# A change to a kernel

A Trainium2 kernel in raw Bass. Each change is traced through the code before it is run; then its result is given, and at the end why.

## The inputs

From the reference program:

~~~python
D_MODEL = 1024
BATCH = 1
SEQ = 1024
DEPTH = 1
MLA_HEADS = 8
MLA_NOPE = 64
MLA_ROPE = 32
MLA_V = 64
MLA_Q_RANK = 256
MLA_KV_RANK = 128
ROPE_THETA = 10000.0
DIFF_HEADS = 4
DIFF_HEAD_DIM = 64
DIFF_V = 2 * DIFF_HEAD_DIM
T5_BUCKETS = 32
T5_MAX_DIST = 128
N_EXPERTS = 32
TOP_K = 4
D_EXPERT = 1024
SWIGLU_LIMIT = 7.0
SWIGLU_ALPHA = 1.702
Q_BLOCK = 128
EXPERT_BLOCK = 128
NORM_EPS = 1e-5
NEG_INF = -1e30
OFF_KV = MLA_Q_RANK
OFF_DQ = OFF_KV + MLA_KV_RANK + MLA_ROPE
OFF_DK = OFF_DQ + DIFF_HEADS * 2 * DIFF_HEAD_DIM
OFF_DV = OFF_DK + DIFF_HEADS * 2 * DIFF_HEAD_DIM
OFF_GATE = OFF_DV + DIFF_HEADS * DIFF_V
IN_TOTAL = OFF_GATE + 2 * D_MODEL
IN_SPLITS = (OFF_KV, OFF_DQ, OFF_DK, OFF_DV, OFF_GATE)
kernel_name = "hybrid_mla_diffattn_t5_moe"
_drawn_inputs = setup_inputs
def setup_inputs(seed: int = 0) -> dict:
    key = jax.random.key(seed)
    ks = jax.random.split(key, 24)
    f32 = jnp.float32
    def nrm(k, shape, scale):
        return jax.random.normal(k, shape, f32) * scale
    mla_q_out = MLA_HEADS * (MLA_NOPE + MLA_ROPE)
    mla_kv_out = MLA_HEADS * (MLA_NOPE + MLA_V)
    x = jax.random.normal(ks[0], (BATCH, SEQ, D_MODEL), f32)
    offset = jax.random.randint(ks[1], (BATCH, 1), 0, 4096, dtype=jnp.int32)
    positions = (offset + jnp.arange(SEQ, dtype=jnp.int32)[None, :]).astype(jnp.int32)
    return {
        "x": x,
        "positions": positions,
        "norm_mix": 1.0 + nrm(ks[2], (DEPTH, D_MODEL), 0.02),
        "w_in": nrm(ks[3], (DEPTH, D_MODEL, IN_TOTAL), D_MODEL ** -0.5),
        "mla_q_norm": 1.0 + nrm(ks[4], (DEPTH, MLA_Q_RANK), 0.02),
        "w_q_b": nrm(ks[5], (DEPTH, MLA_Q_RANK, mla_q_out), MLA_Q_RANK ** -0.5),
        "mla_kv_norm": 1.0 + nrm(ks[6], (DEPTH, MLA_KV_RANK), 0.02),
        "w_kv_b": nrm(ks[7], (DEPTH, MLA_KV_RANK, mla_kv_out), MLA_KV_RANK ** -0.5),
        "diff_lambda": nrm(ks[8], (DEPTH, 4, DIFF_HEAD_DIM), 0.1),
        "diff_subln": 1.0 + nrm(ks[9], (DEPTH, DIFF_V), 0.02),
        "rel_bias": nrm(ks[10], (T5_BUCKETS, DIFF_HEADS), 0.5),
        "w_up_mla": nrm(ks[11], (DEPTH, MLA_HEADS * MLA_V, D_MODEL), (MLA_HEADS * MLA_V) ** -0.5),
        "w_up_diff": nrm(ks[12], (DEPTH, DIFF_HEADS * DIFF_V, D_MODEL), (DIFF_HEADS * DIFF_V) ** -0.5),
        "w_out": nrm(ks[13], (DEPTH, D_MODEL, D_MODEL), D_MODEL ** -0.5),
        "norm_ffn": 1.0 + nrm(ks[14], (DEPTH, D_MODEL), 0.02),
        "w_router": nrm(ks[15], (DEPTH, D_MODEL, N_EXPERTS), D_MODEL ** -0.5),
        "b_router": nrm(ks[16], (DEPTH, N_EXPERTS), 0.01),
        "w1": nrm(ks[17], (DEPTH, N_EXPERTS, D_MODEL, 2 * D_EXPERT), D_MODEL ** -0.5),
        "b1": nrm(ks[18], (DEPTH, N_EXPERTS, 2 * D_EXPERT), 0.02),
        "w2": nrm(ks[19], (DEPTH, N_EXPERTS, D_EXPERT, D_MODEL), D_EXPERT ** -0.5),
        "b2": nrm(ks[20], (DEPTH, N_EXPERTS, D_MODEL), 0.02),
        "norm_final": 1.0 + nrm(ks[21], (D_MODEL,), 0.02),
    }
def setup_inputs(seed=0):
    import zlib
    import numpy as np
    out = dict(_drawn_inputs(seed))
    spreads = {}
    factors = {'mla_q_norm': 4.626,
     'mla_kv_norm': 4.683,
     'b1': 16.43,
     'b2': 18.856,
     'norm_final': 20.755,
     'diff_subln': 16.491,
     'b_router': 3.928,
     'norm_ffn': 4.101}
    for name, (base, spread) in spreads.items():
        noise = np.random.default_rng([zlib.crc32(name.encode()), seed]).standard_normal(out[name].shape)
        drawn = base * np.exp(spread * noise) if base else spread * noise
        out[name] = __import__('jax').numpy.asarray(drawn.astype(out[name].dtype))
    for name, factor in factors.items():
        out[name] = (out[name] * factor).astype(out[name].dtype)
    return out
~~~

## The kernel

This version passes the check below. Parts that the changes do not touch are left out, as marked.

~~~python
from contextlib import ExitStack
import numpy as np
import concourse.bass as bass
from concourse import mybir
F32 = mybir.dt.float32
I32 = mybir.dt.int32
U32 = mybir.dt.uint32
ALU = mybir.AluOpType
ACT = mybir.ActivationFunctionType
AX = mybir.AxisListType.X
P = 128
SEQ = 1024
D = 1024
KT = D // P
TT = SEQ // P
HALF = 512
# ... lines 17 to 21 left out
DIFF_HEADS, DIFF_DIM, DIFF_V = 4, 64, 128
LAMBDA_INIT = 0.8 - 0.6
BUCKETS, MAX_DIST = 32, 128
MLA_SCALE = float(HEAD_QK) ** -0.5
DIFF_SCALE = float(DIFF_DIM) ** -0.5
# ... lines 27 to 30 left out
OFF_DV = OFF_DK + DIFF_HEADS * 2 * DIFF_DIM
OFF_GATE = OFF_DV + DIFF_HEADS * DIFF_V
EXPERTS, TOP_K, D_EXP = 32, 4, 1024
FT = D_EXP // P
# ... lines 35 to 40 stand in the diff
TK = TT * TOP_K
CODE, MOST = 2048, 1000
DUMMY = SEQ
ROWS = SEQ + JOB
# ... lines 45 to 47 left out
R = 16384
# ... lines 49 to 66 left out
ORDER = 10240
XG, B1_T, ACT_T, XT, EG, YG = 0, 2048, 2560, 4608, 6656, 40960
# ... lines 69 to 94 left out
class Since:
    def __init__(self, sem, count):
        self.sem, self.count = sem, count
class Chain:
    def __init__(self, eng, sem, base=0):
        self.eng, self.sem, self.n = eng, sem, base
    def step(self, ins):
        ins.then_inc(self.sem, 1)
        self.n += 1
        self.eng.wait_ge(self.sem, self.n)
# ... lines 105 to 109 left out
def parts(g, scope, n, rows=8):
    g.parts = [scope.enter_context(g.nc.sbuf_tensor(f"parts{s}_{g.generation}", [P, rows * SEQ], mybir.dt.float32r)) for s in range(n)]
    g.generation += 1
def setup(nc, ctx):
# ... lines 114 to 116 left out
    g.sem = lambda name: ctx.enter_context(nc.semaphore(name))
# ... lines 118 to 121 left out
    g.before = g.sb("before", [P, P])
# ... lines 123 to 136 left out
    g.entries, g.rows = g.sb("entries", [P, (JOBS + 2) * 2 * JH]), g.sb("rows", [P, 2 * JH], I32)
# ... lines 138 to 149 left out
def at(g, off, n):
    for tensor, start in zip(g.arena, SEGMENTS):
        if start <= off and off + n <= start + tensor.shape[1]:
            return tensor[:, off - start:off - start + n]
    raise ValueError("a region lies across segments of the arena")
def tiled(g, off, a, n):
    return at(g, off, a * n).rearrange("p (a n) -> p a n", a=a)
def bank(g, b, n=1):
    return g.banks[:, b * HALF:(b + n) * HALF]
DV_EARLY = 3
def stage_front(g, io):
# ... lines 161 to 172 left out
        g.sem(n) for n in ("projected", "lat_out", "lat_sq", "lat_sum", "lat_root", "lat_done"))
    row_made, row_out, row_moved, row_flipped, bias_made, bias_masked = (
        g.sem(n) for n in ("row_made", "row_out", "row_moved", "row_flipped", "bias_made", "bias_masked"))
    g.row_made, g.row_out = row_made, row_out
    value_made, value_out, angles, trig, steps = (
        g.sem(n) for n in ("value_made", "value_out", "angles", "trig", "latent_steps"))
# ... lines 179 to 185 left out
    rows = g.rope
# ... lines 187 to 196 left out
    with nc.Block() as block:
# ... lines 198 to 243 left out
        def _(act):
            act.dma_start(g.gain_mix[:, :], io.norm_mix.rearrange("a (k p) -> (a p) k", p=P)).then_inc(gains_in, 16)
            act.wait_ge(filled, 6)
            for t in range(TT):
# ... lines 248 to 250 left out
                nc.scalar.activation(root8[:, t:t + 1], total[:, t:t + 1], ACT.Sqrt,
                                     scale=1.0 / D, bias=g.eps[:, 0:1]).then_inc(norm_known, 1)
# ... lines 253 to 259 left out
            nc.scalar.activation(root[:, 0:SEQ], bank(g, 0, 2), ACT.Sqrt, scale=1.0 / Q_RANK, bias=g.eps[:, 0:1]).then_inc(lat_root, 1)
            nc.scalar.activation(root[:, SEQ:], bank(g, 2, 2), ACT.Sqrt, scale=1.0 / KV_RANK, bias=g.eps[:, 0:1]).then_inc(lat_root, 1)
            act.wait_ge(angles, 1)
            nc.scalar.activation(at(g, SIN, SEQ), arg_sin, ACT.Sin, scale=rows[:, 1:2]).then_inc(trig, 1)
            nc.scalar.activation(at(g, COS, SEQ), arg_cos, ACT.Sin).then_inc(trig, 1)
        @block.tensor
        def _(pe):
# ... lines 267 to 289 left out
            nc.tensor.matmul(bank(g, 2)[0:DIFF_HEADS, 0:383], rel, onehot, start=True, stop=True).then_inc(row_made, 1)
# ... lines 291 to 328 left out
        def _(dve):
# ... lines 330 to 369 left out
            dve.wait_ge(row_made, 1)
            nc.vector.tensor_copy(by_distance, bank(g, 2)[0:DIFF_HEADS, 0:383]).then_inc(row_out, 1)
            for m in range(3):
# ... lines 373 to 377 left out
                if m == 1:
                    argument(0.25, arg_cos)
                    dve.sem_inc(angles, 1)
# ... lines 381 to 401 left out
            for h in range(DIFF_HEADS):
                nc.vector.tensor_scalar(bias_t[:, h, :], bank(g, 4 + h % 2)[:, (h // 2) * 256:(h // 2) * 256 + 256],
                                        bias_far[:, h:h + 1], None, ALU.subtract).then_inc(bias_made, 1)
# ... lines 405 to 431 left out
def move_pair_biases(g, io, pool):
# ... lines 433 to 437 left out
    with pool.Fori(0, TT) as i:
        for n in range(1 + DIFF_HEADS):
            pool.wait_ge(g.general_steps, GENERAL_STEPS * i + (3 + 2 + n * (1 + 2 * (BUCKETS - 1))))
            pool.sem_inc(g.carried, 1)
            pool.dma_start(io.pair_bias[n, bass.ds(i * P, P), :], v.acc if n else v.mask).then_inc(g.general_dma, 16)
            pool.wait_ge(g.general_dma, GENERAL_OUT * i + (GENERAL_IN + 16 * (n + 1)))
            pool.sem_inc(g.carried, 1)
# ... lines 445 to 453 left out
        chain = Chain(dve, g.general_steps, GENERAL_STEPS * i + first.n)
# ... lines 455 to 471 left out
        for to, step, col, n in ((0, NOPE, 0, NOPE), (2 * NOPE, ROPE, NOPE, ROPE),
                                 (2 * NOPE + 2 * ROPE, ROPE, NOPE + half, half),
                                 (2 * NOPE + 2 * ROPE + half, ROPE, NOPE, half)):
# ... lines 475 to 502 left out
def stage_mla(g, io):
# ... lines 504 to 506 left out
        g.sem(n) for n in ("side_made", "side_taken", "q_rotated", "rot_steps"))
# ... lines 508 to 526 left out
    with nc.Block() as block:
# ... lines 528 to 535 left out
        def _(pool):
            def bring_masks(general):
# ... lines 538 to 541 left out
                with pool.Fori(0, MLA_HEADS // 2) as hp:
                    for u in range(UNITS):
                        pool.wait_ge(scored, UNITS * hp + (u + 1))
                        pool.sem_inc(g.carried, 1)
                        pool.dma_start(mask[:, u % 2, :], io.pair_bias[0, (u % TT) * P:(u % TT + 1) * P, :]).then_inc(g.general_dma, 16)
                        pool.wait_ge(g.general_dma, MLA_MASKS_IN + 16 * (UNITS * hp + (u + 1)))
                        pool.sem_inc(g.carried, 1)
            either(g, pool, bring_masks)
        @block.tensor
        def _(pe):
            def attend(general):
# ... lines 553 to 556 left out
                def side(n, k):
# ... lines 558 to 563 left out
                    cols = slice(half * HALF, (half + 1) * HALF)
# ... lines 565 to 628 left out
        def _(dve):
# ... lines 630 to 634 left out
            def attend(general):
# ... lines 636 to 638 left out
                def side(n):
# ... lines 640 to 642 left out
                    cols = slice(half * HALF, (half + 1) * HALF)
# ... lines 644 to 690 left out
        def _(act):
            def attend(general):
                end, late_before = key_range(general)
                def side(n):
# ... lines 695 to 701 left out
                    cols = slice(half * HALF, (half + 1) * HALF)
# ... lines 703 to 772 left out
def stage_diff(g, io):
# ... lines 774 to 784 left out
    first, second = slice(0, DIFF_DIM), slice(DIFF_DIM, P)
# ... lines 786 to 790 left out
    with nc.Block() as block:
# ... lines 792 to 812 left out
        def _(pe):
            def attend(general):
# ... lines 815 to 826 left out
                def score(u, c):
# ... lines 828 to 832 left out
                    cols = slice(i * P, (i + 1) * P)
# ... lines 834 to 883 left out
        def _(dve):
# ... lines 885 to 891 left out
            nc.vector.tensor_scalar(g.lam[:, 5:6], g.lam[:, 4:5], -LAMBDA_INIT, None, ALU.add).then_inc(lam_steps, 1)
            dve.wait_ge(lam_steps, 3)
            nc.vector.tensor_copy(g.lam[:, 6:7], g.lam[:, 5:6]).then_inc(y_out, 2)
            def attend(general):
                end, late_before = key_range(general)
                ahead, fill, done = unit_plan(general)
                def low(n):
                    h, kind, c = unit_of(n, general)
                    cols, src = slice(c * HALF, (c + 1) * HALF), unit_bank(n, general)
                    dve.wait_ge(hi_made, n + 1)
                    if kind == KEY:
                        k0, k1 = k_c[h % 2]
                        nc.vector.tensor_tensor(k_low[h % 2][0][first, cols], src[first], k0[first, cols], ALU.subtract)
                        nc.vector.tensor_tensor(k_low[h % 2][1][second, cols], src[second], k1[second, cols], ALU.subtract).then_inc(lo_made, 1)
                    else:
                        nc.vector.scalar_tensor_tensor(out=q_c[0][second, cols], in0=src[first], scalar=DIFF_SCALE, in1=q_c[0][first, cols],
                                                       op0=ALU.mult, op1=ALU.subtract)
                        nc.vector.scalar_tensor_tensor(out=q_c[1][first, cols], in0=src[second], scalar=DIFF_SCALE, in1=q_c[1][second, cols],
                                                       op0=ALU.mult, op1=ALU.subtract).then_inc(lo_made, 1)
                def row_max(u):
                    h, i = divmod(u, TT)
                    keys, near = (end(i) + 1) * P, 0 if general else max(0, i - 1) * P
                    for c in range(2):
# ... lines 915 to 917 left out
                        if general:
                            dve.wait_ge(g.general_dma, DIFF_BIASES_IN + 16 * (u + 1))
                            nc.vector.tensor_tensor(sc, sc, pair_bias[:, i % 2, :], ALU.add).then_inc(biased, 1)
                        else:
                            nc.vector.tensor_tensor(sc[:, near:keys], sc[:, near:keys],
                                                    bias_t[:, h, 2 * P - (keys - near):2 * P], ALU.add).then_inc(biased, 1)
                        dve.wait_ge(biased, s + 1)
                        nc.vector.reduce_max(neg_max[:, s % HALVES:s % HALVES + 1], sc[:, 0:keys], AX, negate=True).then_inc(max_known, 1)
                def combine(u):
# ... lines 927 to 934 left out
                    nc.vector.scalar_tensor_tensor(out=prob[:, s, 0:keys], in0=prob[:, s + 1, 0:keys], scalar=share[:, i:i + 1],
                                                   in1=prob[:, s, 0:keys], op0=ALU.mult, op1=ALU.add).then_inc(combined, 1)
# ... lines 937 to 967 left out
        def _(act):
            nc.scalar.activation(g.lam[:, 2:4], g.lam[:, 0:2], ACT.Exp).then_inc(lam_steps, 1)
            def attend(general):
                end, late_before = key_range(general)
                ahead, fill, done = unit_plan(general)
                def high(n):
                    h, kind, c = unit_of(n, general)
                    cols, src = slice(c * HALF, (c + 1) * HALF), unit_bank(n, general)
# ... lines 976 to 998 left out
                def copy_early(u):
                    keys = min(HALF, (end(u % TT) + 1) * P)
                    act.wait_ge(turned0, u + 1)
                    nc.scalar.activation(prob_t[:, u % 2, 0:keys], bank(g, 4)[:, 0:keys], ACT.Copy).then_inc(pt_act, 1)
# ... lines 1003 to 1023 left out
def stage_merge(g, io):
# ... lines 1025 to 1040 left out
    with nc.Block() as block:
        @block.sync
        def _(sp):
# ... lines 1044 to 1053 left out
            sp.dma_start(at(g, W_OUT, OUT_FIRST * D).rearrange("p (k n) -> p k n", n=D), out_weights(io)[:, 0:OUT_FIRST, :]).then_inc(g.w_out_in[0], 16)
        @block.tensor
        def _(pe):
# ... lines 1057 to 1068 left out
            pe.sem_inc(made, 2)
            with pe.Fori(0, KT // 2) as i:
                for s in range(2):
                    pe.wait_ge(w_tile[s], 64 * i + 64)
                    for h in range(2):
                        n = 4 * i + 2 * s + h
                        pe.wait_ge(merged, n + 1)
                        cols = slice(h * HALF, (h + 1) * HALF)
# ... lines 1077 to 1090 left out
        def _(act):
            act.wait_ge(sub_steps, GAIN)
            nc.scalar.activation(g.ssq[:, :], g.ssq[:, :], ACT.Sqrt, scale=1.0 / DIFF_V, bias=g.eps[:, 0:1]).then_inc(sub_steps, 1)
# ... lines 1094 to 1100 left out
            for k in range(KT):
                nc.scalar.activation(h_hi[:, k, :], ht[:, k, :], ACT.Copy).then_inc(h_hi_ready, 1)
            def high(s, rounds):
                act.wait_ge(w_tile[s], 64 * rounds + 64)
                nc.scalar.activation(w_parts[:, s, 0], at(g, W_MERGE + 3072 * s, 2 * SEQ).rearrange("p (b k n) -> p b k n", b=2, k=KT),
                                     ACT.Copy).then_inc(w_hi_ready, 1)
# ... lines 1107 to 1120 left out
        def _(dve):
            dve.sem_inc(merged, 2)
# ... lines 1123 to 1138 left out
            for k in range(KT):
                dve.wait_ge(h_hi_ready, k + 1)
                nc.vector.tensor_tensor(h_lo[:, k, :], ht[:, k, :], h_hi[:, k, :], ALU.subtract).then_inc(h_lo_ready, 1)
            def low(f, s):
                dve.wait_ge(w_hi_ready, f + 1)
                nc.vector.tensor_tensor(w_parts[:, s, 1], at(g, W_MERGE + 3072 * s, 2 * SEQ).rearrange("p (b k n) -> p b k n", b=2, k=KT),
                                        w_parts[:, s, 0], ALU.subtract).then_inc(w_lo_ready, 1)
            def merge(i, last):
                for s in range(2):
                    if not (last and s == 1):
                        low(2 * i + s + 1, 1 - s)
                    for h in range(2):
# ... lines 1151 to 1155 left out
                        nc.vector.tensor_tensor(out[:, bass.ds(2 * i + s, 1), h * HALF:(h + 1) * HALF], gate[:, 2 * h, :],
                                                gate[:, 2 * h + 1, :], ALU.add).then_inc(merged, 1)
# ... lines 1158 to 1178 left out
def stage_out(g, io):
# ... lines 1180 to 1202 left out
    with nc.Block() as block:
# ... lines 1204 to 1247 left out
        def _(pe):
# ... lines 1249 to 1274 left out
            def rank(t):
# ... lines 1276 to 1278 left out
                cols = bank(g, 7)[:, t * EXPERTS:(t + 1) * EXPERTS]
                nc.tensor.matmul(cols, g.before[:, :], member[:, t, :], start=True, stop=False)
                nc.tensor.matmul(cols, g.ones[:, :], earlier[:, t, :], start=False, stop=True).then_inc(placed, 1)
# ... lines 1282 to 1294 left out
        def _(act):
# ... lines 1296 to 1299 left out
            for t in range(TT):
# ... lines 1301 to 1303 left out
                nc.scalar.activation(root[:, t:t + 1], total[:, t:t + 1], ACT.Sqrt, scale=1.0 / D, bias=g.eps[:, 0:1]).then_inc(rooted, 1)
# ... lines 1305 to 1309 left out
        def _(dve):
            chain = g.chain = Chain(dve, chain_s)
            def add(t):
# ... lines 1313 to 1318 left out
                nc.vector.tensor_tensor(x2[:, t, :], bank(g, 2 * s, 2), x[:, s, :], ALU.add).then_inc(added, 1)
# ... lines 1320 to 1327 left out
            def choose(t):
                dve.wait_ge(scored, t + 1)
                nc.vector.tensor_tensor(logits[:, t, :], bank(g, 6)[:, 0:EXPERTS], b_r, ALU.add).then_inc(biased, 1)
# ... lines 1331 to 1335 left out
            def member_of(t):
                ranks = slice(t * TOP_K, (t + 1) * TOP_K)
                dve.wait_ge(chosen, t + 1)
                nc.vector.tensor_tensor(wts[:, ranks], best_v[:, t, 0:TOP_K], best_v[:, t, 0:1].broadcast_to([P, TOP_K]),
                                        ALU.subtract).then_inc(shifted, 1)
# ... lines 1341 to 1344 left out
                nc.vector.tensor_tensor(earlier[:, t + 1, :], earlier[:, t, :], member[:, t, :], ALU.add).then_inc(ranked, 1)
# ... lines 1346 to 1381 left out
def stage_route(g, io):
# ... lines 1383 to 1396 left out
    job_id, key, code, place_f = (at(g, ORDER + 64 * n, JOBS) for n in range(4))
    before, perm = at(g, ORDER + 256, JOBS)[0:JOBS], at(g, ORDER + 320, JOBS)[0:JOBS]
    turn, key_of = at(g, ORDER + 384, 1)[0:JOBS], at(g, ORDER + 400, 1)[0:JOBS]
    code_of = at(g, ORDER + 448, P)[0:JOBS]
    with nc.Block() as block:
        @block.gpsimd
        def _(pool):
# ... lines 1404 to 1408 left out
            pool.dma_start(first, io.lists[0:JOB, :].rearrange("(h p) c -> p h c", p=P)).then_inc(g.ent_in, 16)
            pool.wait_ge(g.ent_in, 16)
            nc.gpsimd.tensor_copy(g.rows[:, 0:JH], first.bitcast(I32)[:, :, 0]).then_inc(g.rows_known, 1)
# ... lines 1412 to 1423 left out
        def _(pe):
# ... lines 1425 to 1430 left out
            for t in range(TT):
# ... lines 1432 to 1441 left out
                if t == 5:
                    pe.wait_ge(keyed.sem, keyed.count + 1)
                    nc.tensor.transpose(bank(g, 3)[0:JOBS, 0:P], key, g.ident[:, :])
                    nc.tensor.transpose(bank(g, 3)[0:JOBS, P:2 * P], code, g.ident[:, :]).then_inc(counted, 1)
            pe.wait_ge(keyed.sem, keyed.count + 2)
            nc.tensor.matmul(bank(g, 0)[:, 0:JOBS], code_of, perm, start=True, stop=True).then_inc(counted, 1)
        @block.scalar
        def _(act):
            act.wait_ge(gates_turned, 1)
            nc.scalar.activation(gates_t, bank(g, 4, 2)[0:EXPERTS], ACT.Copy).then_inc(gates_out, 1)
        @block.vector
        def _(dve):
            chain = g.chain
            def add_bias(t):
                dve.wait_ge(bias_made, t + 1)
                nc.vector.tensor_tensor(v.x2[:, t, :], v.x2[:, t, :], bank(g, 4 + 2 * (t % 2), 2), ALU.add).then_inc(based, 1)
# ... lines 1458 to 1475 left out
            chain.step(nc.vector.tensor_tensor(job_d, job_e, job_d, ALU.subtract))
            chain.step(nc.vector.tensor_scalar(job_d, job_d, 1.0, None, ALU.add))
            chain.step(nc.vector.reduce_sum(job_e, past, AX))
            chain.step(nc.vector.tensor_scalar(job_e, job_e, float(EXPERTS - 1), None, ALU.min))
            add_bias(2)
            chain.step(nc.vector.tensor_copy(job_w, job_d))
            chain.step(nc.vector.scalar_tensor_tensor(out=job_d, in0=job_e, scalar=float(LIST // JOB), in1=job_d, op0=ALU.mult, op1=ALU.add))
            chain.step(nc.vector.tensor_scalar(place_f[:, EXPERTS:JOBS], job_d, float(EXPERTS * LIST // JOB - 1), None, ALU.min))
            chain.step(nc.vector.tensor_scalar(place_f[:, 0:EXPERTS], v.expert_row, float(LIST // JOB), None, ALU.mult))
# ... lines 1485 to 1490 left out
            chain.step(nc.vector.reduce_sum(job_n, past2, AX))
            add_bias(4)
            chain.step(nc.vector.scalar_tensor_tensor(out=job_n, in0=job_w, scalar=-float(JOB), in1=job_n, op0=ALU.mult, op1=ALU.add))
# ... lines 1494 to 1500 stand in the diff
            dve.wait_ge(keyed.sem, keyed.count + 1)
            add_bias(5)
            dve.wait_ge(bias_turned, 1)
            src = bank(g, 2)[:, :].rearrange("p (f e) -> p e f", e=EXPERTS)
            chain.step(nc.vector.tensor_copy(b1_t[:, :, 0:FT], src[:, :, 0:FT]))
            chain.step(nc.vector.tensor_scalar(b1_t[:, :, FT:], src[:, :, FT:], 1.0, None, ALU.add))
# ... lines 1507 to 1515 left out
            chain.step(nc.vector.tensor_copy(code, bank(g, 0)[:, 0:JOBS]))
            chain.step(nc.vector.tensor_scalar(g.job_place[:, 0:JOBS], code, 1.0 / CODE, -0.5 * MOST / CODE, ALU.mult, ALU.add))
            chain.step(nc.vector.tensor_scalar(g.job_expert[:, 0:JOBS], code, 1.0 / (CODE * LIST // JOB),
# ... lines 1519 to 1524 left out
def load_weights(g, io, eng, expert, slot):
    w1, w2 = weight_slots(g)
    if slot < 4:
        src = io.w1.rearrange("e (k p) n -> p e k n", p=P)
        for s in range(2):
            col = s * D_EXP + slot * 2 * P
            eng.dma_start(w1[slot][:, s].unsqueeze(1), src[:, bass.ds(expert, 1), :, col:col + 2 * P]).then_inc(g.w_in[slot], 16)
    else:
        src = io.w2.rearrange("e (k p) n -> p e k n", p=P)
        col = (slot - 4) * HALF
        eng.dma_start(w2[slot - 4].unsqueeze(1), src[:, bass.ds(expert, 1), :, col:col + HALF]).then_inc(g.w_in[slot], 16)
FEW = 16
W1_PIECES, W2_PIECES = 16, 8
USES = W1_PIECES // 2 + W2_PIECES - 2
def gather_rows(g, io, pool, halves):
    xg = tiled(g, XG, JH, D)
    for h in range(JH):
        rows = P if h < halves else FEW
# ... lines 1543 to 1545 left out
class Closing:
    def __init__(self, g):
        self.x, self.y, self.gain = tiled(g, R, TT, D), tiled(g, R + TT * D, TT, D), at(g, XG, D)
# ... lines 1549 to 1552 left out
def stage_experts(g, io):
# ... lines 1554 to 1556 left out
    yg_free = g.sem("moe_yg_free")
    made, g_ready, l_ready, s_ready, gs_ready, act_ready = (
        g.sem("moe_" + n) for n in ("made", "g_ready", "l_ready", "s_ready", "gs_ready", "act_ready"))
    y_made, yg_dve, yg_act = (g.sem("moe_" + n) for n in ("y_made", "yg_dve", "yg_act"))
    act_hi_ready, act_lo_ready, w_hi_ready, w_lo_ready, piece_used = (
        g.sem("moe_" + n) for n in ("act_hi_ready", "act_lo_ready", "w_hi_ready", "w_lo_ready", "piece_used"))
    w1, w2 = weight_slots(g)
# ... lines 1564 to 1569 stand in the diff
    narrow_slots = slots + [g.parts[0][:, (2 + n) * KT * JOB:(3 + n) * KT * JOB] for n in range(2)]
    first_part = [slots[p % 4].rearrange("p (s k n) -> p s k n", s=2, k=KT) for p in range(W1_PIECES)]
    first_of = lambda p: w1[p // 4][:, p // 2 % 2, :, p % 2 * P:(p % 2 + 1) * P]
    second_part = lambda q, wide: (slots[q % 4] if wide else narrow_slots[q % 6]).rearrange("p (s f n) -> p s f n", s=2, f=2)
    piece_of = lambda q: w2[q // 4][:, 2 * (q % 4):2 * (q % 4) + 2, :]
    v_hi_ready, v_lo_ready, slot_used = Since(g.filled, 6), Since(g.shaped, 4), Since(g.row_out, 1)
    ent = g.entries[:, :].rearrange("p (n h c) -> p n h c", h=JH, c=2)
    b1_t = tiled(g, B1_T, EXPERTS, 2 * FT)
    rows_in, rows_out = (g.rows[:, JH * s:JH * (s + 1)] for s in range(2))
    weight = lambda n, h: g.entries[:, bass.ds(2 * JH * n + (2 * h + 1), 1)]
    entries = io.lists.rearrange("(n h p) c -> p n h c", p=P, h=JH)
    end = Closing(g)
    with nc.Block() as block:
        @block.sync
        def _(sp):
# ... lines 1585 to 1589 left out
            with sp.Fori(1, JOBS) as n:
                with sp.If(total > n):
                    expert = sp.value_load(g.job_expert[0:1, bass.ds(n, 1)], min_val=0, max_val=EXPERTS - 1)
# ... lines 1593 to 1610 left out
        def _(pool):
# ... lines 1612 to 1614 left out
            def find_rows(n, seen):
                nc.gpsimd.tensor_copy(rows_in, ent.bitcast(I32)[:, bass.ds(n, 1), :, 0]).then_inc(rows_known, 1)
                pool.wait_ge(rows_known, seen)
                pool.sem_inc(g.carried, 1)
            def scatter(halves):
                for h in range(JH):
                    rows = P if h < halves else FEW
# ... lines 1622 to 1624 left out
            def by_halves(n, step):
                count = pool.value_load(g.job_count[0:1, bass.ds(n, 1)], min_val=0, max_val=SEQ)
# ... lines 1627 to 1630 left out
            pool.sem_inc(yg_free, 1)
# ... lines 1632 to 1634 left out
            with pool.Fori(0, JOBS) as n:
                with pool.If(total > n):
# ... lines 1637 to 1641 left out
                    pool.wait_ge(yg_dve, 2 * n + 4)
                    pool.wait_ge(yg_act, 2 * n + 4)
                    nc.gpsimd.tensor_copy(rows_out, ent.bitcast(I32)[:, bass.ds(n, 1), :, 0]).then_inc(rows_known, 1)
                    pool.wait_ge(rows_known, 2 * n + 3)
                    pool.sem_inc(g.carried, 1)
                    by_halves(n, scatter)
                    pool.wait_ge(scattered, 32 * n + 32)
                    pool.sem_inc(yg_free, 1)
# ... lines 1650 to 1653 left out
        def _(pe):
            def turn_x(halves):
                for k in range(KT):
                    for h in range(halves):
                        last = nc.tensor.transpose(bank(g, 4 + k // 2)[:, (k % 2) * JOB + h * P:(k % 2) * JOB + (h + 1) * P],
# ... lines 1659 to 1661 left out
            def first_narrow(n, c, s):
                for a in range(2):
                    for k in range(KT):
                        last = nc.tensor.matmul(bank(g, 2 * (c % 2) + s)[:, a * JOB:a * JOB + P], w1[c][:, s, k, a * P:(a + 1) * P],
                                                xt[:, k, 0:P], start=(k == 0), stop=(k == KT - 1))
                last.then_inc(made, 1)
            def first_wide(n, c, s):
                for a in range(2):
                    p = 4 * c + 2 * s + a
                    pe.wait_ge(v_lo_ready.sem, W1_PIECES * n + (v_lo_ready.count + p + 1))
                    for k in range(KT):
                        for y, x in ((0, x_hi), (0, x_lo), (1, x_hi)):
                            last = nc.tensor.matmul(bank(g, 2 * (c % 2) + s)[:, a * JOB:(a + 1) * JOB], first_part[p][:, y, k, :], x[:, k, :],
                                                    start=(k == 0 and y == 0 and x is x_hi), stop=(k == KT - 1 and y == 1))
# ... lines 1676 to 1682 stand in the diff
                    pe.wait_ge(g.w_in[c], 32 * n + 32)
                    if c >= 2:
                        pe.wait_ge(act_ready, 4 * n + (c - 1))
                    for s in range(2):
                        if c < 2:
                            pe.wait_ge((yg_dve, yg_act)[c], 2 * n + (s + 1))
                        (first_wide if wide else first_narrow)(n, c, s)
                pe.wait_ge(gathered, 32 * n + 64)
                with pe.If(next_count > P):
                    turn_x(2)
                with pe.Else():
                    turn_x(1)
                halves = 2 if wide else 1
                if wide:
                    pe.sem_inc(piece_used, 2)
                pe.wait_ge(act_lo_ready, 4 * n + 3)
                for c in range(2):
                    for q in range(4 * c, 4 * c + 4):
# ... lines 1701 to 1713 stand in the diff
                                last.then_inc(slot_used.sem, 1)
                            elif not wide and q < 2:
                                last.then_inc(piece_used, 1)
            pe.wait_ge(gathered, 32)
            turn_x(2)
            total = pe.value_load(g.total[0:1, 0:1], min_val=EXPERTS, max_val=JOBS)
            with pe.Fori(0, JOBS) as n:
                with pe.If(total > n):
# ... lines 1722 to 1730 stand in the diff
            if p % 2 == 0:
                eng.wait_ge(slot_used.sem, USES * n + (slot_used.count + p // 2 + 1))
            else:
                eng.wait_ge(made, 8 * n + (p + 1) // 2)
        def second_free(eng, n, q):
            if q % 4 < 3:
                eng.wait_ge(slot_used.sem, USES * n + (slot_used.count + W1_PIECES // 2 + 3 * (q // 4) + q % 4 + 1))
            else:
                eng.wait_ge(y_made, 4 * n + (2 * (q // 4) + 2))
        @block.scalar
        def _(act):
            def take_x(n, wide):
                if wide:
                    for k in range(KT):
                        if k % 2 == 0:
                            act.wait_ge(x_turned, 4 * n + (k // 2 + 1))
                        last = nc.scalar.activation(x_hi[:, k, :], bank(g, 4 + k // 2)[:, (k % 2) * JOB:(k % 2 + 1) * JOB], ACT.Copy,
                                                    scale=g.gain_ffn[:, k:k + 1])
# ... lines 1749 to 1751 left out
                for k in range(KT // 2, KT):
                    if k % 2 == 0:
                        act.wait_ge(x_turned, 4 * n + k // 2 + 1)
                    nc.scalar.activation(xt[:, k, 0:P], bank(g, 4 + k // 2)[:, (k % 2) * JOB:(k % 2) * JOB + P], ACT.Copy,
                                         scale=g.gain_ffn[:, k:k + 1]).then_inc(xt_act, 1)
            def high(n, q, wide):
# ... lines 1758 to 1765 left out
                nc.scalar.activation(second_part(q, wide)[:, 0], piece_of(q), ACT.Copy).then_inc(w_hi_ready, 1)
            def first_high(n, p):
                if p % 4 == 0:
                    act.wait_ge(g.w_in[p // 4], 32 * n + 32)
# ... lines 1770 to 1776 stand in the diff
                    else:
                        high(n, i - W1_PIECES, True)
                w = JOB if wide else P
                if wide:
                    first_high(n, 3)
                for c in range(4):
                    if wide:
                        for i in range(4, 7):
                            split(4 * c + i)
                    act.wait_ge(g_ready, 8 * n + 2 * c + 2)
                    nc.scalar.activation(sig[:, :, 0:w], glu[:, :, 0:w], ACT.Sigmoid, scale=ALPHA).then_inc(s_ready, 1)
                    if wide:
                        split(4 * c + 7)
                    act.wait_ge(act_ready, 4 * n + (c + 1))
                    nc.scalar.activation(act_hi[:, 2 * c:2 * c + 2, 0:w], act_t[:, 2 * c:2 * c + 2, 0:w], ACT.Copy).then_inc(act_hi_ready, 1)
                    if not wide and c < 3:
                        high(n, 2 * c, False)
                        high(n, 2 * c + 1, False)
                if wide:
                    with act.If(next_count > P):
                        take_x(n + 1, True)
                    with act.Else():
                        take_x(n + 1, False)
                else:
                    take_x(n + 1, False)
                for q in range(4 if wide else 6, 8):
                    high(n, q, wide)
                if wide:
                    with act.If(next_count > P):
                        for p in range(3):
                            second_free(act, n, p + 4)
# ... lines 1808 to 1817 stand in the diff
                first_high(0, p)
            total = act.value_load(g.total[0:1, 0:1], min_val=EXPERTS, max_val=JOBS)
            with act.Fori(0, JOBS) as n:
                with act.If(total > n):
# ... lines 1822 to 1830 stand in the diff
            for t in range(TT):
                act.wait_ge(end.rows_in[t // 2], end.rows_seen + 32)
                nc.scalar.activation(end.y[:, t, :], end.x[:, t, :], ACT.Square, accum_out=end.total[:, t:t + 1]).then_inc(end.squared, 1)
                act.wait_ge(end.squared, TT + t + 1)
                nc.scalar.activation(end.root[:, t:t + 1], end.total[:, t:t + 1], ACT.Sqrt, scale=1.0 / D, bias=g.eps[:, 0:1]).then_inc(end.rooted, 1)
        @block.vector
        def _(dve):
            def take_x(n, wide):
                if wide:
                    for k in range(KT):
                        if k % 2 == 0:
                            dve.wait_ge(xt_act, 4 * n + (k // 2 + 1))
                        last = nc.vector.scalar_tensor_tensor(out=x_lo[:, k, :], in0=bank(g, 4 + k // 2)[:, (k % 2) * JOB:(k % 2 + 1) * JOB],
                                                              scalar=g.gain_ffn[:, k:k + 1], in1=x_hi[:, k, :], op0=ALU.mult, op1=ALU.subtract)
# ... lines 1845 to 1851 left out
            def low(n, q, wide):
                dve.wait_ge(w_hi_ready, 8 * n + (q + 1))
                part = second_part(q, wide)
                nc.vector.tensor_tensor(part[:, 1], piece_of(q), part[:, 0], ALU.subtract).then_inc(w_lo_ready, 1)
# ... lines 1856 to 1862 stand in the diff
                    else:
                        low(n, i - W1_PIECES, True)
                w = JOB if wide else P
                if wide:
                    first_low(n, 3)
                for c in range(4):
# ... lines 1869 to 1871 left out
                    for s, (dst, ready, limit) in enumerate(((glu, g_ready, LIMIT), (lin, l_ready, LIMIT + 1.0))):
                        dve.wait_ge(made, 8 * n + 2 * c + s + 1)
                        for a in range(2):
                            nc.vector.tensor_scalar(dst[:, a, 0:w], bank(g, 2 * (c % 2) + s)[:, a * JOB:a * JOB + w],
                                                    b1_t[:, bass.ds(expert, 1), s * FT + 2 * c + a], limit, ALU.add, ALU.min).then_inc(ready, 1)
                    dve.wait_ge(s_ready, 4 * n + c + 1)
                    dve.wait_ge(g_ready, 8 * n + 2 * c + 2)
                    nc.vector.tensor_tensor(sig[:, :, 0:w], glu[:, :, 0:w], sig[:, :, 0:w], ALU.mult).then_inc(gs_ready, 1)
                    dve.wait_ge(gs_ready, 4 * n + c + 1)
                    dve.wait_ge(l_ready, 8 * n + 2 * c + 2)
                    nc.vector.scalar_tensor_tensor(out=act_t[:, 2 * c:2 * c + 2, 0:w], in0=lin[:, :, 0:w], scalar=1.0 - LIMIT, in1=sig[:, :, 0:w],
# ... lines 1883 to 1891 stand in the diff
                if wide:
                    with dve.If(next_count > P):
                        take_x(n + 1, True)
                    with dve.Else():
                        take_x(n + 1, False)
                else:
# ... lines 1898 to 1907 stand in the diff
                            first_low(n + 1, p)
                    with dve.Else():
                        dve.nop()
            dve.sem_inc(yg_dve, 2)
# ... lines 1912 to 1914 left out
            total = dve.value_load(g.total[0:1, 0:1], min_val=EXPERTS, max_val=JOBS)
            with dve.Fori(0, JOBS) as n:
                with dve.If(total > n):
                    expert = dve.value_load(g.job_expert[0:1, bass.ds(n, 1)], min_val=0, max_val=EXPERTS - 1)
# ... lines 1919 to 1927 stand in the diff
            for t in range(TT):
                dve.wait_ge(end.rooted, t + 2)
                nc.vector.reciprocal(end.inv[:, t:t + 1], end.root[:, t:t + 1]).then_inc(end.inverted, 1)
                dve.wait_ge(end.inverted, TT + t + 1)
# ... lines 1932 to 1983 left out
~~~

## The check

Each version is built for the chip and then run in the instruction-level simulator with its race detector on. The run must end, and the outputs must be finite and agree with the reference within bounds. A version can fail by a data race, a semaphore race, a deadlock, NaN or inf, wrong values, a read of memory that it has not written, or a refusal by the build. The simulator fills memory that was never written with NaN and refuses most reads of bytes that still belong to an earlier tile.

## Change 1, to the kernel above

~~~diff
--- before.py
+++ after.py
@@ -35,6 +35,7 @@
 LIMIT, ALPHA = 7.0, 1.702
 JOB = 256
 JH = JOB // P
+MID = 192
 LIST = SEQ
 EXTRA_JOBS = SEQ * TOP_K // JOB
 JOBS = EXPERTS + EXTRA_JOBS
@@ -1494,7 +1495,7 @@
             chain.step(nc.vector.tensor_scalar(job_n, job_n, 0.0, float(MOST), ALU.max, ALU.min))
             chain.step(nc.vector.tensor_scalar(code[:, 0:EXPERTS], cnt, float(MOST), None, ALU.min))
             chain.step(nc.vector.tensor_tensor(code[:, EXPERTS:JOBS], job_n, used, ALU.mult))
-            chain.step(nc.vector.tensor_scalar(code[:, 0:1], code[:, 0:1], float(P + 1), None, ALU.max))
+            chain.step(nc.vector.tensor_scalar(code[:, 0:1], code[:, 0:1], float(MID + 1), None, ALU.max))
             chain.step(nc.vector.scalar_tensor_tensor(out=key, in0=code, scalar=64.0, in1=job_id, op0=ALU.mult, op1=ALU.subtract))
             chain.step(nc.vector.tensor_scalar(key[:, 0:1], key[:, 0:1], float(64 * 2 * SEQ), None, ALU.add))
             nc.vector.scalar_tensor_tensor(out=code, in0=place_f, scalar=float(CODE), in1=code, op0=ALU.mult, op1=ALU.add).then_inc(keyed.sem, 1)
@@ -1564,6 +1565,7 @@
     xg, yg = tiled(g, XG, JH, D), tiled(g, YG, JH, D)
     xt, act_t = tiled(g, XT, KT, JOB), tiled(g, ACT_T, FT, JOB)
     glu, sig, lin = (tiled(g, EG + n * HALF, 2, JOB) for n in range(3))
+    low_sums, low_added = at(g, EG, D)[0:P // 2], Since(g.row_made, 3)
     act_hi, act_lo, x_hi, x_lo = (g.parts[0][:, n * KT * JOB:(n + 1) * KT * JOB].rearrange("p (k t) -> p k t", k=KT) for n in range(4))
     PIECE = 2 * HALF
     slots = [g.parts[1][:, 2 * PIECE * s:2 * PIECE * (s + 1)] for s in range(4)]
@@ -1676,7 +1678,7 @@
                     if a == 0:
                         last.then_inc(slot_used.sem, 1)
                 last.then_inc(made, 1)
-            def job(n, wide, next_count):
+            def job(n, wide, count, next_count):
                 pe.wait_ge(xt_dve, 2 * n + 2)
                 pe.wait_ge(xt_act, 4 * n + 4)
                 for c in range(4):
@@ -1701,13 +1703,20 @@
                         pe.wait_ge(w_lo_ready, 8 * n + (q + 1))
                         if q == 3:
                             pe.wait_ge(act_lo_ready, 4 * n + 4)
-                        for h in range(halves):
-                            rows = slice(h * P, (h + 1) * P)
+                        def second(h, x, y):
                             for a in range(2):
                                 f = 2 * (q % 4) + a
-                                for x, y in ((act_hi, 0), (act_hi, 1), (act_lo, 0)):
-                                    last = nc.tensor.matmul(bank(g, 2 * c + h), x[:, f, rows], second_part(q, wide)[:, y, a, :],
-                                                            start=(f == 0 and x is act_hi and y == 0), stop=(f == FT - 1 and x is act_lo))
+                                last = nc.tensor.matmul(bank(g, 2 * c + h), x[:, f, h * P:(h + 1) * P], second_part(q, wide)[:, y, a, :],
+                                                        start=(f == 0 and x is act_hi and y == 0), stop=(f == FT - 1 and x is act_hi and y == 1))
+                            return last
+                        for h in range(halves):
+                            second(h, act_hi, 0)
+                            if h == 0:
+                                second(h, act_lo, 0)
+                            else:
+                                with pe.If(count > MID):
+                                    second(h, act_lo, 0)
+                            last = second(h, act_hi, 1)
                             if q % 4 == 3:
                                 last.then_inc(y_made, 3 - halves)
                             elif wide and h == 1:
@@ -1722,9 +1731,9 @@
                     count = pe.value_load(g.job_count[0:1, bass.ds(n, 1)], min_val=0, max_val=SEQ)
                     next_count = pe.value_load(g.job_count[0:1, bass.ds(n + 1, 1)], min_val=0, max_val=SEQ)
                     with pe.If(count > P):
-                        job(n, True, next_count)
+                        job(n, True, count, next_count)
                     with pe.Else():
-                        job(n, False, next_count)
+                        job(n, False, count, next_count)
                 with pe.Else():
                     pe.nop()
         def first_free(eng, n, p):
@@ -1770,7 +1779,7 @@
                 if p >= 4:
                     first_free(act, n, p - 4)
                 nc.scalar.activation(first_part[p][:, 0], first_of(p), ACT.Copy).then_inc(v_hi_ready.sem, 1)
-            def job(n, wide, next_count):
+            def job(n, wide, count, next_count):
                 def split(i):
                     if i < W1_PIECES:
                         first_high(n, i)
@@ -1808,10 +1817,22 @@
                             first_high(n + 1, p)
                     with act.Else():
                         act.nop()
-                act.wait_ge(yg_free, n + 1)
-                for h in range(2 if wide else 1):
-                    act.wait_ge(y_made, 4 * n + (3 + h if wide else 4))
-                    nc.scalar.activation(yg[:, h, HALF:], bank(g, 2 + h), ACT.Copy, scale=weight(n, h)).then_inc(yg_act, 1 if wide else 2)
+                def whole(halves):
+                    act.wait_ge(yg_free, n + 1)
+                    for h in range(halves):
+                        act.wait_ge(y_made, 4 * n + (3 + h if wide else 4))
+                        nc.scalar.activation(yg[:, h, HALF:], bank(g, 2 + h), ACT.Copy, scale=weight(n, h)).then_inc(yg_act, 1 if wide else 2)
+                if not wide:
+                    whole(1)
+                    return
+                with act.If(count > MID):
+                    whole(2)
+                with act.Else():
+                    act.wait_ge(y_made, 4 * n + 2)
+                    nc.scalar.activation(low_sums[:, 0:HALF], bank(g, 1)[P // 2:P], ACT.Copy)
+                    whole(1)
+                    act.wait_ge(y_made, 4 * n + 4)
+                    nc.scalar.activation(low_sums[:, HALF:], bank(g, 3)[P // 2:P], ACT.Copy).then_inc(yg_act, 1)
             act.sem_inc(yg_act, 2)
             take_x(0, True)
             for p in range(3):
@@ -1822,9 +1843,9 @@
                     count = act.value_load(g.job_count[0:1, bass.ds(n, 1)], min_val=0, max_val=SEQ)
                     next_count = act.value_load(g.job_count[0:1, bass.ds(n + 1, 1)], min_val=0, max_val=SEQ)
                     with act.If(count > P):
-                        job(n, True, next_count)
+                        job(n, True, count, next_count)
                     with act.Else():
-                        job(n, False, next_count)
+                        job(n, False, count, next_count)
                 with act.Else():
                     act.nop()
             nc.scalar.activation(g.stat[:, 24:25], g.eps[:, 0:1], ACT.Sqrt).then_inc(end.rooted, 1)
@@ -1856,7 +1877,7 @@
             def first_low(n, p):
                 dve.wait_ge(v_hi_ready.sem, W1_PIECES * n + (v_hi_ready.count + p + 1))
                 nc.vector.tensor_tensor(first_part[p][:, 1], first_of(p), first_part[p][:, 0], ALU.subtract).then_inc(v_lo_ready.sem, 1)
-            def job(n, wide, next_count, expert):
+            def job(n, wide, count, next_count, expert):
                 def split(i):
                     if i < W1_PIECES:
                         first_low(n, i)
@@ -1883,9 +1904,18 @@
                                                    op0=ALU.max, op1=ALU.mult).then_inc(act_ready, 1)
                     if wide:
                         split(4 * c + 7)
-                    dve.wait_ge(act_hi_ready, 4 * n + c + 1)
-                    nc.vector.tensor_tensor(act_lo[:, 2 * c:2 * c + 2, 0:w], act_t[:, 2 * c:2 * c + 2, 0:w], act_hi[:, 2 * c:2 * c + 2, 0:w],
-                                            ALU.subtract).then_inc(act_lo_ready, 1)
+                    fs = slice(2 * c, 2 * c + 2)
+                    def low_act(out, cols):
+                        dve.wait_ge(act_hi_ready, 4 * n + c + 1)
+                        return nc.vector.tensor_tensor(out, act_t[:, fs, cols], act_hi[:, fs, cols], ALU.subtract)
+                    if wide:
+                        with dve.If(count > MID):
+                            low_act(act_lo[:, fs, 0:JOB], slice(0, JOB)).then_inc(act_lo_ready, 1)
+                        with dve.Else():
+                            low_act(act_lo[:, fs, 0:P], slice(0, P))
+                            low_act(act_hi[:, fs, MID:JOB], slice(P, MID)).then_inc(act_lo_ready, 1)
+                    else:
+                        low_act(act_lo[:, fs, 0:P], slice(0, P)).then_inc(act_lo_ready, 1)
                     if not wide and c < 3:
                         low(n, 2 * c, False)
                         low(n, 2 * c + 1, False)
@@ -1898,10 +1928,28 @@
                     take_x(n + 1, False)
                 for q in range(4 if wide else 6, 8):
                     low(n, q, wide)
-                dve.wait_ge(yg_free, n + 1)
-                for h in range(2 if wide else 1):
-                    dve.wait_ge(y_made, 4 * n + (1 + h if wide else 2))
-                    nc.vector.tensor_scalar(yg[:, h, 0:HALF], bank(g, h), weight(n, h), None, ALU.mult).then_inc(yg_dve, 1 if wide else 2)
+                def whole(halves):
+                    dve.wait_ge(yg_free, n + 1)
+                    for h in range(halves):
+                        dve.wait_ge(y_made, 4 * n + (1 + h if wide else 2))
+                        nc.vector.tensor_scalar(yg[:, h, 0:HALF], bank(g, h), weight(n, h), None, ALU.mult).then_inc(yg_dve, 1 if wide else 2)
+                if wide:
+                    with dve.If(count > MID):
+                        whole(2)
+                        dve.sem_inc(low_added.sem, 1)
+                    with dve.Else():
+                        whole(1)
+                        dve.wait_ge(yg_act, 2 * n + 4)
+                        upper = slice(0, P // 2)
+                        for c in range(2):
+                            last = nc.vector.tensor_tensor(low_sums[:, c * HALF:(c + 1) * HALF], low_sums[:, c * HALF:(c + 1) * HALF],
+                                                           bank(g, 1 + 2 * c)[upper], ALU.add)
+                        last.then_inc(low_added.sem, 1)
+                        dve.wait_ge(low_added.sem, n + (low_added.count + 1))
+                        nc.vector.tensor_scalar(yg[upper, 1, :], low_sums, weight(n, 1)[upper], None, ALU.mult).then_inc(yg_dve, 1)
+                else:
+                    whole(1)
+                    dve.sem_inc(low_added.sem, 1)
                 if wide:
                     with dve.If(next_count > P):
                         for p in range(3):
@@ -1919,9 +1967,9 @@
                     count = dve.value_load(g.job_count[0:1, bass.ds(n, 1)], min_val=0, max_val=SEQ)
                     next_count = dve.value_load(g.job_count[0:1, bass.ds(n + 1, 1)], min_val=0, max_val=SEQ)
                     with dve.If(count > P):
-                        job(n, True, next_count, expert)
+                        job(n, True, count, next_count, expert)
                     with dve.Else():
-                        job(n, False, next_count, expert)
+                        job(n, False, count, next_count, expert)
                 with dve.Else():
                     dve.nop()
             dve.wait_ge(end.gain_in, 16)
~~~

### Trace

1. Hunks in order.
   - `MID = 192` is added.
   - `code[:, 0:1]` is floored at 193 instead of 129.
   - `low_sums` is 64 partitions of arena 6656..7679. `low_added` is `Since(g.row_made, 3)`.
   - The PE `job` takes `count`. The second product is regrouped into `second(h, x, y)`, with `act_lo` for h=1 under `pe.If(count > MID)`.
   - The ACT tail splits into `whole(2)`, or copies of banks 1 and 3 partitions 64..127 to `low_sums`.
   - DVE `low_act` may write `act_hi[:, fs, 192:256]`.
   - The DVE tail adds banks 1 and 3 partitions 0..63 to `low_sums`, scales into `yg[0:64, 1, :]`, and steps `low_added`.
   - The call sites pass `count`.

2. Arithmetic of a job with count 160. ACT writes `act_hi` columns 0..255. DVE then writes the residue of columns 128..191 into columns 192..255. For h=1 the stationary operand is columns 128..255, so PSUM partitions 0..63 hold hi products and 64..127 hold residue products for the same tokens, both against `y=0` and `y=1`. Their sum is the full product, including a lo·lo term that the old form dropped. Source and destination widths are 64 and 64, disjoint. Values agree.

3. Does DVE overwrite `act_hi` too early or too late? It waits `act_hi_ready >= 4n+c+1`, so the ACT write of that chunk is complete. PE waits `act_lo_ready` 4n+3 before q=0 (f 0..5) and 4n+4 at q=3 (f 6,7). The increment rides on the second of the two DVE instructions, and that queue is strict FIFO, so `act_lo[0:P]` is covered as well.

4. Accumulation flags. At q=0, `start` is set only for f=0, `act_hi`, y=0, the first matmul into that bank. The f=1 matmul of that call follows without it, then the others. `stop` falls on f=7, `act_hi`, y=1, issued last. The zero region is one bank and h=0 and h=1 use different banks (0/1, then 2/3), so neither clears the other. With the branch skipped for h=1, the group still opens and closes properly. `last` is always the y=1 matmul outside the branch. An `If` without `Else` also stands in the language's own example. The semaphore increments do not depend on the branch.

5. `y_made` in a wide job: c=0 gives 4n+1 and 4n+2, c=1 gives 4n+3 and 4n+4. The ACT short path waits 4n+2 before bank 1, 4n+3 in `whole(1)` before bank 2, and 4n+4 before bank 3. DVE waits 4n+1 for bank 0. No reader meets a PE write to its bank.

6. Could DVE and ACT read bank 1 or bank 3 together? ACT adds one to `yg_act` in `whole(1)` (2n+3) and one on the bank 3 copy (2n+4). DVE waits 2n+4 before either add. The first `low_sums` copy has no increment, but ACT is FIFO and its later copy carries one. DVE's bank 3 read inherits y_made 4n+4 through ACT. No collision.

7. Does the next job's PE overwrite a bank still being read? Bank 1 (c=0, s=1) waits `yg_dve >= 2(n+1)+2 = 2n+4`; DVE gives 2n+3 on bank 0 and 2n+4 only on the final scale, after both adds. Bank 3 waits only on `yg_act`, which is raised before DVE reads bank 3. PE however reaches c=1 only after the c=0, s=1 wait on `yg_dve` 2n+4, and that wait covers the bank 3 read. Bank 0 at 2n+3 and bank 2 at `yg_act` 2n+3 have no other reader. This closes by program order on PE.

8. `low_sums` lies over `glu` (6656..7167) and `sig` (7168..7679). ACT writes it after passing `act_ready` 4n+4, which follows every DVE read of both. The next `glu` write is on DVE after its own read of `low_sums`; the next `sig` write by ACT waits `g_ready` of n+1, incremented after that read in DVE order. `lin` at 7680 is untouched. Both old tiles and the joined range must sit in one arena segment; `SEGMENTS` is left out, and XT ends exactly at 6656, so nothing printed suggests a cut at 7168.

9. Same-engine dependency: two adds, then the scale reads both halves. The second add increments `low_added` and DVE waits for it, which the Trainium skill's VectorE perf-modes page requires for a read after write. FIFO covers the first add. Count: each live job adds exactly one (`sem_inc` in full or narrow jobs), so job n waits base+n+1. Jobs 0, 5 and 39 need 4, 9 and 43. Base 3 depends on earlier `row_made` increments; the row matmul is printed, many front and middle lines are omitted, and `g.row_made` was already exported. The base cannot be settled from the printed lines.

10. Unwritten data: the short path leaves `yg[64:128, 1, :]` alone. Job 0 is forced to at least 193, so both engines run `whole(2)` and fill all of `yg` first. Later short jobs carry stale finite rows. The expert-stage scatter sends 128 rows for h=1, and rows 192 and up lie past the count, in dummy entries. `act_lo` columns 128.. are not read on the short path. The floor of 193 stays below `MOST` and leaves the key order intact, since job 0's key gets its own large addition.

11. Legality. Each add has one PSUM and one SBUF input, both starting at partition 0. The ACT copies go from partition 64 to 0 with 64 partitions, a quadrant-aligned shift such as the diff stage makes on DVE. `weight(n, 1)[upper]` is [64,1], and output and input are both [64,1024].

12. Deadlock: DVE now waits for ACT, which waits for q=7 on PE. PE needs `w_lo_ready` 8n+8, issued by DVE's `low` loop before the tail, and ACT's `high` loop also precedes. ACT's early `first_high` pieces for n+1 wait `slot_used` for q=4..6, which PE supplies without DVE's tail. `yg_free` n+1 comes from the previous scatter, whose `yg_dve` and `yg_act` counts stay two per job. No cycle.

13. `yg[0:64, 1, HALF:]` is now a DVE write. It comes after `yg_free` n+1 in `whole(1)`, and Pool waits `yg_dve` 2n+4, so scatter is ordered on both sides.

14. Weighing: no printed line yields a fault. The riskiest new access is DVE's read of bank 3, closed by PE's earlier `yg_dve` wait for c=0, s=1. The remaining doubt is the unseen base 3 of `row_made`, where too high a value would hang the first short job. The forecast is a pass.

Verdict before the run: it passes the check (chance of passing: 80 in 100).

### Result

The version failed with a data race.

~~~text
RaceCondition: Single-core race (core 0)
WRITE(arena0_0) without proper synchronization with prior op READ(arena0_0) which is DVE instruction #1803, but this WRITE is only synchronized with DVE instructions through #1802.
Prior Instruction I-15306 : DVE TensorScalarPtr out=[dt.float32@arena4_5_set+1024:[[2048, 64], [1, 1024]]] in=[dt.float32@arena0_0_set+6656:[[8192, 64], [1, 1024]], dt.float32@entries_set:R[DVE_tmp_15309][[200, 64], [1, 1]]] op0=AluOpType.mult reverse0=False op1=AluOpType.bypass reverse1=False apply_transpose=False is_tensor_scalar_addr=False is_scalar_tensor_tensor=False is_tensor_tensor_scan=False negate_second_output=False  update:S[moe_yg_dve]++1
Current Instruction I-15337 : DVE TensorScalarPtr out=[dt.float32@arena0_0_set+6656:[[8192, 128], [1, 128]]] in=[dt.float32@banks_set:[[4096, 128], [1, 128]], dt.float32@arena0_0_set:R[DVE_tmp_15344][[8192, 128], [16, 1]], 7] op0=AluOpType.add reverse0=False op1=AluOpType.min reverse1=False apply_transpose=False is_tensor_scalar_addr=False is_scalar_tensor_tensor=False is_tensor_tensor_scan=False negate_second_output=False  update:S[moe_g_ready]++1
~~~

## Trying a fix

The prior instruction, DVE #1803, reads `low_sums` (64 partitions, 1024 columns from 6656) for the scale into `yg[upper, 1, :]`. The current instruction is the next narrow job's first `glu` write (128 columns from 6656, input bank 0). The change laid `low_sums` over `glu`. Its `low_added` wait covers only the last add, #1802. The `made` wait before the write descends from PE's bank 0 wait, `yg_dve` 2n+3, raised by `whole(1)`; the scale raises 2n+4. DVE program order, on which step 8 relied, is no completion wait. A wide successor gains the order through `first_low` and `v_lo_ready`. The repair must await 2n+4; doing so directly after the scale covers every successor. No same slip shows elsewhere: `act_ready` covers ACT's `low_sums` copies, and `g_ready` the next `sig` write.

~~~diff
--- before.py
+++ after.py
@@ -1948,4 +1948,5 @@
                         dve.wait_ge(low_added.sem, n + (low_added.count + 1))
                         nc.vector.tensor_scalar(yg[upper, 1, :], low_sums, weight(n, 1)[upper], None, ALU.mult).then_inc(yg_dve, 1)
+                        dve.wait_ge(yg_dve, 2 * n + 4)
                 else:
                     whole(1)
~~~

`yg_dve` starts at 2 and gains two per job, so 2n+4 is exactly the scale's increment, and every later DVE write to `glu` follows its completion. DVE waits only on its own issued instruction, so no deadlock arises, and later increments follow the wait. The synchronization through #1802 also supports the `row_made` base 3. The remaining risk is a hidden fault in later narrow jobs or the closing stage. Chance of passing: 88 in 100.

The patched version passed the check.

The run confirms that a direct wait on the scale's increment closes the reported race and that no second fault was behind it; the patched version was not run on a chip. The patch cures the fault and keeps the change whole. It gives up the overlap of the scale with DVE's following work, also before a wide successor, which the try found already ordered. The base of `row_made` stays 3.

## Why change 1 failed

The rule that decides the case, that DVE queue order does not order a write after an earlier read, comes from the message. In the passing kernel the last DVE reader of `glu` incremented `gs_ready`, and DVE waited for it. The Trainium skill's TensorE page calls DVE strict FIFO. A later write would have to overtake an earlier instruction's reads, so likely only the checker objects. No chip run shows it.

The trace in hindsight. Step 8 went wrong: "The next `glu` write is on DVE after its own read of `low_sums`". It took issue order on one queue for completion order. Step 9 asked for a semaphore between the adds and the scale, but the trace did not ask the same of the scale and what next overwrites its input.

Step 7 had the needed line in hand. `pe.wait_ge((yg_dve, yg_act)[c], 2 * n + (s + 1))` waits for the scale only at s=1 of the next job, and the first `glu` write consumes s=0. The kernel's own waits after same-engine steps, such as `dve.wait_ge(gs_ready, 4 * n + c + 1)`, hinted at the rule.

Step 8's `sig` argument also speaks of "in DVE order", but it holds: ACT waits for `g_ready`, which a DVE instruction queued behind the scale raises. Step 14's "no printed line yields a fault" falls with step 8's claim about `glu`, since the printed waits leave that gap open. The doubt in step 9 about base 3 is answered by the patched version, which keeps it and passes.

To carry over. When scratch is laid over a tile that the same engine rewrites in the next loop trip, check that a count raised by the scratch's last reader, or by a later compute instruction of its queue (not a `sem_inc` or nop), is waited for before the first rewrite, directly or through another engine, or that an explicit drain of the engine stands between. Follow that first rewrite's own wait chain, not a later one's.
